# A change to a kernel

A Trainium2 kernel in Tile. Each change is traced through the code before it is run; then its result is given, and at the end why.

## The inputs

From the reference program:

~~~python
D_MODEL = 1024
BATCH = 1
SEQ = 256
DEPTH = 2
HEAD_DIM = 64
ROPE_THETA = 10000.0
BLOCK = 128
LN_EPS = 1e-5
POOL_WINDOWS = (2, 4, 8, 16)
POOL_GROUP = 64
POOL_WIDTH = len(POOL_WINDOWS) * POOL_GROUP
SWA_WINDOW = 128
SWA_Q_HEADS = 12
SWA_KV_HEADS = 4
SWA_Q_DIM = SWA_Q_HEADS * HEAD_DIM
SWA_KV_DIM = SWA_KV_HEADS * HEAD_DIM
DIL_PAIRS = ((128, 1), (512, 4), (2048, 16))
DIL_Q_HEADS = 8
DIL_KV_HEADS = 2
DIL_Q_DIM = DIL_Q_HEADS * HEAD_DIM
DIL_KV_DIM = DIL_KV_HEADS * HEAD_DIM
DIL_GROUP_IN = DIL_Q_DIM + 2 * DIL_KV_DIM
CONV_WIDTH = 512
CONV_K = 3
D_FF = 2816
N_EXPERTS = 8
TOP_K = 2
D_FF_EXPERT = 3584
MOE_BLOCK = 256
ALPHA = (2 * DEPTH) ** 0.25
BETA = (8 * DEPTH) ** -0.25
N_EVEN = (DEPTH + 1) // 2
N_ODD = DEPTH // 2
EVEN_IN = POOL_WIDTH + SWA_Q_DIM + 2 * SWA_KV_DIM
EVEN_MIX = POOL_WIDTH + SWA_Q_DIM
C_IN = len(DIL_PAIRS) * DIL_GROUP_IN
ODD_IN = C_IN + 3 * CONV_WIDTH
ODD_MIX = DIL_Q_DIM + CONV_WIDTH
~~~

The reference program's inputs, by name, type and shape:

~~~text
x: float32 [1, 256, 1024]
positions: int32 [1, 256]
ln_w: float32 [2, 2, 1024]
ln_b: float32 [2, 2, 1024]
even_w_in: float32 [1, 1024, 1536]
pool_w: float32 [1, 4, 64, 64]
pool_scale: float32 [1, 256]
swa_sinks: float32 [1, 12]
even_w_out: float32 [1, 1024, 1024]
ffn_w_gate: float32 [1, 1024, 2816]
ffn_w_up: float32 [1, 1024, 2816]
ffn_w_down: float32 [1, 2816, 1024]
odd_w_in: float32 [1, 1024, 3840]
conv_w: float32 [1, 3, 512]
odd_w_out: float32 [1, 1024, 1024]
router_w: float32 [1, 1024, 8]
moe_w_gate: float32 [1, 8, 1024, 3584]
moe_w_up: float32 [1, 8, 1024, 3584]
moe_w_down: float32 [1, 8, 3584, 1024]
~~~

## The kernel

This version passes the check below. Parts that the changes do not touch are left out, as marked.

~~~python
from contextlib import ExitStack
import numpy as np
import concourse.bass as bass
import concourse.tile as tile
from concourse import mybir
from concourse._compat import with_exitstack
from concourse.bass import ds
F32 = mybir.dt.float32
F32R = mybir.dt.float32r
BF16 = mybir.dt.bfloat16
I32 = mybir.dt.int32
AF = mybir.ActivationFunctionType
OP = mybir.AluOpType
AX = mybir.AxisListType
PSUM = bass.MemoryType.PSUM
T, D, HD = 256, 1024, 64
KC = D // 128
ALPHA = float((2 * 2) ** 0.25)
LN_EPS = 1e-5
F_DENSE, F_MOE, NE = 2816, 3584, 8
NFC = F_DENSE // 128
NCH = F_MOE // 512
PIECE = 2048
EVEN_PIECES, FFN_PIECES, ODD_PIECES = 10, NFC + NFC // 2, 19
MOE_BASE = EVEN_PIECES + FFN_PIECES + ODD_PIECES
OUT_BASE = MOE_BASE - 4
PER_EXPERT = NCH * 6
NPIECES = MOE_BASE + NE * PER_EXPERT + 6
NEG = -1e30
DILS = (1, 4, 16)
RAW1, RAW2, RAW3, AHEAD, HALVED = 2, 3, 6, 3, MOE_BASE + 4
FILL = [-2, -1, 0, 2, 7, 9]
LIMIT, UFROM = 6, 1
KEEP, FINE = (15, 15, 5, 8), 10
C_ID, C_IOTA, C_INV, C_RANK, C_FOLD, C_END = 0, 128, 256, 288, 296, 304
B_ID, B_TRI, B_ONE, B_MASK = 0, 128, 256, 384
M_EVA, M_EVB, M_ODA, M_ODB, M_END = 0, 128, 384, 768, 1536
def f32_consts():
    c = np.zeros((128, C_END), np.float32)
    c[:, C_ID:C_IOTA] = np.eye(128)
    c[:, C_IOTA:C_INV] = np.arange(128)
    c[:, C_INV:C_RANK] = np.float32(10000.0) ** (-np.arange(32, dtype=np.float32) / np.float32(32))
    c[:, C_RANK:C_FOLD] = 8 - np.arange(8)
    c[:16, C_FOLD:C_END] = np.tile(np.eye(8), (2, 1))
    return c
def bf16_consts():
    i = np.arange(128)[:, None]
    j = np.arange(128)[None, :]
    c = np.zeros((128, B_MASK + M_END), np.float32)
    c[:, B_ID:B_TRI] = np.eye(128)
    c[:, B_TRI:B_ONE] = i < j
    c[:, B_ONE:B_MASK] = 1.0
    m = c[:, B_MASK:]
    m[:, M_EVA:M_EVB] = np.where(j <= i, 0, NEG)
    m[:, M_EVB:M_EVB + 128] = np.where(i + 128 - j <= 127, 0, NEG)
    m[:, M_EVB + 128:M_ODA] = np.where(j <= i, 0, NEG)
    for g, dil in enumerate(DILS):
        own = np.where((j <= i) & ((i - j) % dil == 0), 0, NEG)
        d = i + 128 - j
        m[:, M_ODA + g * 128:M_ODA + g * 128 + 128] = own
        m[:, M_ODB + g * 256:M_ODB + g * 256 + 128] = np.where((d % dil == 0) & (d // dil <= 128), 0, NEG)
        m[:, M_ODB + g * 256 + 128:M_ODB + g * 256 + 256] = own
    return c
def windows():
    c = np.zeros((128, 4, 384), np.float32)
    s = np.arange(128)[:, None]
    for g, w in enumerate((2, 4, 8, 16)):
        for lo, hi, s0, t0 in ((0, 256, 0, 0), (256, 384, 128, 128)):
            t = np.arange(hi - lo)[None, :] + t0
            lag = t - s - s0
            mean = np.float32(1) / np.minimum(t + 1, w).astype(np.float32)
            c[:, g, lo:hi] = np.where((lag >= 0) & (lag < w), mean, 0) - (lag == 0)
    return c
@with_exitstack
def trunk(ctx, tc, stream, x_tok, x_t, pos, ln_w, ln_b, pool_bd, pool_sc, sinks, conv_w, router, cf, cb, windows,
          out, taps={}):
    nc = tc.nc
    def tap(name, ap):
        if name in taps:
            nc.gpsimd.dma_start(taps[name], ap)
    consts = ctx.enter_context(tc.tile_pool(name="consts", bufs=1))
    small = ctx.enter_context(tc.tile_pool(name="small", bufs=2))
    big = ctx.enter_context(tc.tile_pool(name="big", bufs=1))
    wsp = ctx.enter_context(tc.tile_pool(name="wsp", bufs=AHEAD + 1))
    wlp = ctx.enter_context(tc.tile_pool(name="wlp", bufs=AHEAD))
    raw1 = ctx.enter_context(tc.tile_pool(name="raw1", bufs=RAW1))
    early = ctx.enter_context(ExitStack())
    ep = early.enter_context(tc.tile_pool(name="early", bufs=1))
    ps1 = ctx.enter_context(tc.tile_pool(name="ps1", bufs=4, space=PSUM))
    wide = ctx.enter_context(ExitStack())
    ps2 = None
    def open_wide(pair):
        nonlocal ps2
        wide.close()
        ps2 = wide.enter_context(tc.tile_pool(name="ps2", bufs=2 if pair else 4, space=PSUM))
    def bank():
        return ps1.tile([128, 512], F32, name="bank")
    def bank2():
        return ps2.tile([128, 1024], F32, name="bank2")
    def acc():
        return ps2.tile([128, 512], F32, name="acc")
    def acc2():
        return [acc(), acc()]
    def big_tile(tag, pool=big):
        return pool.tile([128, KC * T], F32R, name=tag)
    def tok(i):
        return slice(i * 128, (i + 1) * 128)
    def split(hi, lo, src):
        nc.scalar.copy(hi, src)
        nc.vector.tensor_sub(lo, src, hi.bitcast(F32))
    class Weights:
        def __init__(self):
            self.order = list(range(MOE_BASE + 4))
            for s in range(1, NE * NCH):
                self.order += [MOE_BASE + 6 * s + j for j in range(6)]
            self.order += [MOE_BASE + 6 * NE * NCH + j for j in (4, 5)]
            self.raw, self.split, self.owner = {}, {}, {}
            self.free = {(raw1, "raw"): RAW1}
            self.held = 0
            self.limit = LIMIT
            self.taken = self.used = 0
            self.at_hi = self.at_lo = (0, 0)
        def slot(self, dt=F32):
            pool = next(p for p in self.free if self.free[p])
            self.free[pool] -= 1
            return pool, pool[0].tile([128, PIECE], dt, name="raw", tag=pool[1])
        def load(self):
            k = len(self.owner)
            self.owner[k], self.raw[k] = self.slot()
            self.fetch(k, range(2))
        def fetch(self, k, parts, of=2):
            w = PIECE // of
            for q in parts:
                c = slice(q * w, (q + 1) * w)
                nc.sync.dma_start(self.raw[k][:, c], stream[self.order[k]][:, c])
        def top_up(self):
            while len(self.owner) < len(self.order) and sum(self.free.values()) > self.held:
                self.load()
        def lend(self, tag):
            self.free[big, tag] = 1
            self.top_up()
        def hold(self, n):
            self.held += n
            self.top_up()
        def borrow(self):
            self.held -= 1
            return self.slot(F32R)
        def give_back(self, pool):
            self.free[pool] += 1
            self.top_up()
        def units(self, k):
            if k == 0:
                return 4
            return 2 if k < HALVED or k >= len(self.order) - FINE else 1
        def cut(self, at):
            k, q = at
            w = PIECE // self.units(k)
            return slice(q * w, (q + 1) * w)
        def step(self, at):
            k, q = at
            return (k, q + 1) if q + 1 < self.units(k) else (k + 1, 0)
        def hi(self, ahead=AHEAD):
            k, q = self.at_hi
            if k not in self.raw or k - self.used > ahead or k >= self.limit:
                return False
            if q == 0:
                self.split[k] = [wsp.tile([128, PIECE], F32R, name="wh"), None]
            c = self.cut(self.at_hi)
            nc.scalar.copy(self.split[k][0][:, c], self.raw[k][:, c])
            self.at_hi = self.step(self.at_hi)
            return True
        def lo(self):
# ... lines 173 to 175 left out
            if q == 0:
                if k == MOE_BASE - 1:
                    wl = big_tile("xth")
                else:
                    wl = (ep if k < OUT_BASE and k % 4 == 3 else wlp).tile([128, PIECE], F32R, name="wl")
# ... lines 181 to 188 left out
            return True
        def pump(self, n=1, full=False):
            for _ in range(n):
                self.hi(AHEAD if full else AHEAD - 1)
                k = self.at_lo[0]
                if k - self.used < AHEAD - 1 if k >= MOE_BASE else self.step(self.at_lo) != self.at_hi:
                    self.lo()
        def take(self, n):
            while self.at_lo <= (self.taken, self.units(self.taken) - 1):
                if self.at_lo == self.at_hi:
                    assert self.hi()
                assert self.lo()
            wh, wl = self.split[self.taken]
            self.taken += 1
            if n is None:
                return wh, wl
            return (wh.rearrange("p (k n) -> p k n", n=n), wl.rearrange("p (k n) -> p k n", n=n))
        def drop(self, pump=1):
            self.split.pop(self.used)
            if self.used == MOE_BASE - 1:
                self.lend("xth")
            self.used += 1
            self.pump(pump * self.units(self.used))
    dummy = consts.tile([128, 1], F32, name="dummy")
    def warm(func, after):
        nc.scalar.activation(dummy, after[:, :1], func, bias=eps, scale=0.0)
    def mm3(o, ah, al, bh, bl, start, stop):
        nc.tensor.matmul(o, ah, bh, start=start, stop=False)
        nc.tensor.matmul(o, al, bh, start=False, stop=False)
        nc.tensor.matmul(o, ah, bl, start=False, stop=stop)
    def keep(n):
        b = bank()
        for _ in range(n):
            nc.tensor.matmul(b[:, :384], identb, cbf, start=True, stop=True)
    W = Weights()
    x = consts.tile([128, 2, D], F32, name="x")
    cst = consts.tile([128, C_END], F32, name="cst")
    cbf = consts.tile([128, B_MASK], BF16, name="cbf")
    masks = ep.tile([128, M_END], BF16, name="masks")
    identf = cst[:, C_ID:C_IOTA]
    identb = cbf[:, B_ID:B_TRI]
    posi = small.tile([128, 2], I32, name="posi")
    psc = small.tile([128, 2], F32, name="psc")
    pbd = ep.tile([128, 2, 128], F32, name="pbd")
    snk = ep.tile([128, 12], F32, name="snk")
    nsnk = ep.tile([128, 12], F32, name="nsnk")
    cw = ep.tile([128, 4, 3], F32, name="cw")
    rw = consts.tile([128, KC, NE], F32, name="rw")
    eps = consts.tile([128, 1], F32, name="eps")
    xth, xtl = [big_tile(t).rearrange("p (k t) -> p k t", t=T) for t in ("xth", "xtl")]
    mh, ml = [big_tile(t).rearrange("p (k t) -> p k t", t=T) for t in ("mh", "ml")]
    ones_row = consts.tile([1, 128], F32, name="ones_row")
    nc.vector.memset(eps, LN_EPS)
    nc.vector.memset(ones_row, 1.0)
    def rope(pool, src, i, heads, is_q):
        n = heads * HD
        t = 3 if is_q else 0
        s4 = src.rearrange("p (h a f) -> p h a f", a=2, f=32)
        r = pool.tile([128, 512], F32, name="rope_r", tag="p")
        w = pool.tile([128, 512], F32, name="rope_w", tag="pt")
        r4 = r[:, :n].rearrange("p (h a f) -> p h a f", a=2, f=32)
        w4 = w[:, :n].rearrange("p (h a f) -> p h a f", a=2, f=32)
        nc.vector.tensor_mul(r4, s4, tab[:, i, t, None, None, :].to_broadcast([128, heads, 2, 32]))
        for a in range(2):
            nc.vector.tensor_mul(w4[:, :, a], s4[:, :, 1 - a],
                                 tab[:, i, t + 2 - a, None, :].to_broadcast([128, heads, 32]))
        nc.vector.tensor_add(r[:, :n], r[:, :n], w[:, :n])
        return r[:, :n].rearrange("p (h d) -> p h d", d=HD)
    def split_q(pool, q, heads):
        qs = pool.tile([128, 8, 2, HD], F32R, name="qs")
        split(qs[:, :heads, 0], qs[:, :heads, 1], q)
        return qs
    def flip_q(qs, i, heads, qt, h0):
        for c in range(0, heads, 4):
            b = bank()
            for h in range(4):
                nc.tensor.transpose(b[:, h * 128:(h + 1) * 128],
                                    qs[:, c + h].rearrange("p a d -> p (a d)").bitcast(F32), identf)
            nc.scalar.copy(qt[:, h0 + c:h0 + c + 4, tok(i)], b.rearrange("p (h t) -> p h t", t=128))
    def split_k(pool, k, heads):
        ks = pool.tile([128, 2, heads, 2, HD], F32R, name="ks")
        kb = k[:, :, None, :].to_broadcast([128, heads, 2, HD])
        split(ks[:, 0, :heads], ks[:, 1, :heads], kb)
        return ks
    def flip_k(ks, i, heads, kth, ktl, h0):
        for s, dst in enumerate((kth, ktl)):
            b = bank()
            for h in range(heads):
                nc.tensor.transpose(b[:, h * 128:(h + 1) * 128],
                                    ks[:, s, h].rearrange("p a d -> p (a d)").bitcast(F32), identf)
            nc.scalar.copy(dst[:, h0:h0 + heads, tok(i)],
                           b[:, :heads * 128].rearrange("p (h t) -> p h t", t=128))
    def mix_scale(pool, o, rden, heads):
        os = pool.tile([128, heads * HD], F32, name="o_sb", bufs=1)
        for src, c, n in o:
            nc.vector.tensor_mul(os[:, c:c + n].rearrange("p (h d) -> p h d", d=HD),
                                 src.rearrange("p (h d) -> p h d", d=HD),
                                 rden[:, c // HD:(c + n) // HD, None].to_broadcast([128, n // HD, HD]))
        return os
    def mix_flip(os, i, heads):
        for c in range(0, heads // 2, 4):
            m = min(4, heads // 2 - c)
            b = bank()
            for k in range(m):
                nc.tensor.transpose(b[:, k * 128:(k + 1) * 128], os[:, (c + k) * 128:(c + k + 1) * 128], identf)
            split(mh[:, c:c + m, tok(i)], ml[:, c:c + m, tok(i)],
                  b[:, :m * 128].rearrange("p (k t) -> p k t", t=128))
    def load_ln(layer, which, wb=None):
        if wb is None:
            wb = ep.tile([128, 2, D], F32, name="ln_wb")
        for a, src in enumerate((ln_w, ln_b)):
            row = src[layer, which]
            nc.sync.dma_start(wb[:, a], bass.AP(tensor=row.tensor, offset=row.offset, ap=[[0, 128], [1, D]]))
        return wb
    class Norm:
        def __init__(self, i, wb):
            self.i, self.wb = i, wb
            self.st = small.tile([128, 2, 6], F32, name="ln_st")
        def add(self, h, o):
            z = x[:, self.i, h * 512:(h + 1) * 512]
            nc.vector.scalar_tensor_tensor(z, z, ALPHA, o, op0=OP.mult, op1=OP.add)
            self.stat(h)
        def stat(self, h):
            nc.vector.bn_stats(self.st[:, h], x[:, self.i, h * 512:(h + 1) * 512])
        def finish(self):
            self.mv = small.tile([128, 2], F32, name="ln_mv")
            nc.vector.bn_aggr(self.mv, self.st)
            self.rs = small.tile([128, 1], F32, name="ln_rs")
            nc.scalar.activation(self.rs, self.mv[:, 1:2], AF.Sqrt, bias=eps)
        def centre(self, m):
            z = x[:, self.i, m]
            nc.vector.scalar_tensor_tensor(z, z, self.mv[:, 0:1], self.wb[:, 0, m], op0=OP.subtract, op1=OP.mult)
        def invert(self):
            nc.vector.reciprocal(self.rs, self.rs)
        def scale(self, m):
            z = x[:, self.i, m]
            nc.vector.scalar_tensor_tensor(z, z, self.rs, self.wb[:, 1, m], op0=OP.mult, op1=OP.add)
        def chunk(self, c):
            m = slice(c * 128, c * 128 + 256)
            self.centre(m)
            if c == 0:
                self.invert()
            self.scale(m)
        def flip(self, c):
            b = bank()
            for k in range(2):
                nc.tensor.transpose(b[:, k * 128:(k + 1) * 128],
                                    x[:, self.i, (c + k) * 128:(c + k + 1) * 128], identf)
            src = b[:, :256].rearrange("p (k t) -> p k t", t=128)
            hi, lo = xth[:, c:c + 2, tok(self.i)], xtl[:, c:c + 2, tok(self.i)]
            nc.scalar.copy(hi, src)
            self.late = lambda: nc.vector.tensor_sub(lo, src, hi.bitcast(F32))
        def to_xt(self):
            self.finish()
            for c in range(0, KC, 2):
                self.chunk(c)
                if c:
                    self.late()
                yield
                self.flip(c)
            self.late()
            yield
    def advance(gen, n=1):
        for _ in range(n):
            if gen is not None:
                next(gen, None)
    def finish(gen):
        for _ in gen:
            pass
    def proj_tok(o, piece, i, k0):
        wh, wl = piece
        for k in range(wh.shape[1]):
            mm3(o, xth[:, k0 + k, tok(i)], xtl[:, k0 + k, tok(i)], wh[:, k], wl[:, k],
                k0 + k == 0, k0 + k == KC - 1)
    def proj_feat(p, spread=False):
        wh, wl = p
        b = [bank(), bank()] if spread else [bank()] * 2
        o = [b[c][:, c * T:(c + 1) * T] for c in range(2)]
        steps = [(c, k) for k in range(KC) for c in range(2)] if spread else \
                [(c, k) for c in range(2) for k in range(KC)]
        for c, k in steps:
            s = slice(c * 128, (c + 1) * 128)
            mm3(o[c], wh[:, k, s], wl[:, k, s], xth[:, k], xtl[:, k], k == 0, k == KC - 1)
        return o
# ... lines 373 to 375 left out
        def mm(o, q, i, ks=range(4)):
            wh, wl = pieces[q]
            for k in ks:
                kk = 4 * (q % 2) + k
                mm3(o[q // 2], mh[:, kk, tok(i)], ml[:, kk, tok(i)], wh[:, k], wl[:, k], kk == 0, kk == KC - 1)
# ... lines 381 to 389 left out
    def pipeline(units, stages, after, fill=None):
        n, d = len(units), len(stages)
        live = [None] * n
        for t in range(n + d - 1):
            for s, stage in enumerate(stages):
                u = t - s
                if 0 <= u < n:
                    live[u] = stage(units[u], live[u])
                    if s == 0 and fill is not None:
                        fill(u)
                    if s == d - 1:
                        after(u)
    with tc.tile_pool(name="tmpp", bufs=1, side="right") as tmpp:
        xraw = tmpp.tile([128, KC, T], F32, name="xraw")
        def load_x(c):
            nc.sync.dma_start(xraw[:, c:c + 2], x_t[:, c:c + 2])
        def split_x(c):
            split(xth[:, c:c + 2], xtl[:, c:c + 2], xraw[:, c:c + 2])
        spin = tmpp.tile([128, 512], BF16, name="spin")
        nc.vector.memset(spin, 0.0)
        b = bank()
        for _ in range(KEEP[3]):
            nc.tensor.matmul(b, spin[:, :128], spin, start=True, stop=True)
        for k in range(2):
            W.owner[k], W.raw[k] = W.slot()
        load_x(0)
        W.fetch(0, range(0, 2), 4)
# ... lines 417 to 419 left out
        W.fetch(1, range(0, 1))
        load_x(6)
        W.fetch(1, range(1, 2))
        nc.sync.dma_start(cst, cf)
        nc.sync.dma_start(posi, pos)
        nc.gpsimd.dma_start(cbf, cb[:, :B_MASK])
        nc.gpsimd.dma_start(masks, cb[:, B_MASK:])
        for c in range(0, KC, 2):
            split_x(c)
            for _ in range(2 if c < 4 else 1):
                W.hi()
                W.lo()
        tab = ep.tile([128, 2, 6, 32], F32, name="tab")
        posf = tmpp.tile([128, 2], F32, name="posf")
        nc.vector.tensor_copy(posf, posi)
        ang = tmpp.tile([128, 2, 32], F32, name="ang")
        for i in range(2):
            nc.vector.tensor_scalar(ang[:, i], cst[:, C_INV:C_RANK], posf[:, i:i + 1], None, op0=OP.mult)
        turn = tmpp.tile([128, 2, 32], F32, name="turn")
        nc.vector.tensor_scalar(turn, ang, float(np.float32(1 / (2 * np.pi))), None, op0=OP.mult)
        nc.vector.tensor_scalar(turn, turn, 12582912.0, None, op0=OP.add)
        nc.vector.tensor_scalar(turn, turn, -12582912.0, None, op0=OP.add)
        for part in (-6.28125, -0.0019350051879882812, -3.019916050561733e-07):
            nc.vector.scalar_tensor_tensor(ang, turn, part, ang, op0=OP.mult, op1=OP.add)
        nc.vector.tensor_scalar(ang, ang, 3.1415925, -3.1415925, op0=OP.min, op1=OP.max)
        nc.scalar.activation(tab[:, :, 1, :], ang, AF.Sin)
        nc.vector.tensor_scalar(turn, ang, -1.0, None, op0=OP.mult)
        nc.vector.tensor_tensor(ang, ang, turn, op=OP.max)
        nc.vector.tensor_scalar(ang, ang, -1.0, float(np.float32(np.pi / 2)), op0=OP.mult, op1=OP.add)
        nc.scalar.activation(tab[:, :, 0, :], ang, AF.Sin)
        warm(AF.Exp, tab[:, 0, 0])
        nc.vector.tensor_scalar(tab[:, :, 2, :], tab[:, :, 1, :], -1.0, None, op0=OP.mult)
        nc.vector.tensor_scalar(tab[:, :, 3:6, :], tab[:, :, 0:3, :], HD ** -0.5, None, op0=OP.mult)
        W.hi(), W.hi(), W.lo(), W.lo()
        open_wide(False)
        kvb = acc2()
        for j in range(2):
# ... lines 457 to 459 left out
            W.drop(0)
    nc.sync.dma_start(pbd, pool_bd)
    nc.sync.dma_start(psc, pool_sc)
    nc.sync.dma_start(snk, bass.AP(tensor=sinks.tensor, offset=sinks.offset, ap=[[0, 128], [1, 12]]))
    nc.sync.dma_start(cw, conv_w)
    nc.sync.dma_start(rw, router)
    nc.sync.dma_start(x, x_tok.rearrange("(i p) d -> p i d", p=128))
    with tc.tile_pool(name="ev1", bufs=1) as e1, tc.tile_pool(name="ev2", bufs=2) as e2:
        wb = load_ln(0, 0)
        win = e1.tile([128, 4, 384], F32, name="win")
        nc.sync.dma_start(win, windows)
        qt = e1.tile([128, 12, T], F32R, name="qt")
        kth = e1.tile([128, 4, T], F32R, name="kth")
        ktl = e1.tile([128, 4, T], F32R, name="ktl")
        v = e1.tile([128, 2, 4, HD], F32, name="v")
# ... lines 475 to 501 left out
        u_tok = e1.tile([128, 2, T], F32, name="u_tok")
        dif = e1.tile([128, 2 * T], F32, name="dif")
        pool_w = W.take(256)
        def ev_fill(u):
            if u < 2:
                flip_q(qs[u], u, 4, qt, 8)
                b = bank()
                proj_tok(b[:, :256], pool_w, u, 0)
                nc.scalar.copy(u_tok[:, u], b[:, :256])
                if u == 1:
                    W.drop(0)
        nc.vector.tensor_scalar(nsnk, snk, -1.0, None, op0=OP.mult)
        nms, dens = [[e2.tile([128, 12], F32, name=f"{nm}{i}", bufs=1) for i in range(2)] for nm in ("nm", "den")]
        outs, mixes = {}, {}
        def ev_scores(un, _):
# ... lines 517 to 531 left out
            p = e2.tile([128, 4, 256], F32, name="p", tag="p")
# ... lines 533 to 537 left out
        def ev_flip(un, p):
            i, hq = un
            pt = e2.tile([128, 8, 128], F32, name="pt", tag="pt")
            for c in range(i + 1):
                pb = bank()
                for j in range(4):
                    a, k = divmod(4 * c + j, i + 1)
                    nc.tensor.transpose(pb[:, j * 128:(j + 1) * 128], p[:, a, k * 128:(k + 1) * 128], identf)
                eng = nc.vector.tensor_copy if c == 0 else nc.scalar.copy
                eng(pt[:, 4 * c:4 * c + 4].rearrange("p c t -> p (c t)"), pb)
            return pt
        def ev_values(un, pt):
            i, hq = un
            if hq == 0:
                outs[i] = [bank(), bank()]
            for a in range(4):
                h = 4 * hq + a
                o = outs[i][h // 8][:, h % 8 * HD:h % 8 * HD + HD]
                for k in range(i + 1):
                    nc.tensor.matmul(o, pt[:, a * (i + 1) + k], v[:, k, h // 3], start=k == 0, stop=k == i)
        def ev_after(u):
            if u % 3 == 2:
                i = u // 3
                es = e2.tile([128, 12], F32, name="es")
# ... lines 562 to 577 left out
            if u == 4:
# ... lines 579 to 582 left out
                pm = e1.tile([128, 2, T], F32, name="pm")
# ... lines 584 to 630 left out
    with tc.tile_pool(name="ffn", bufs=3) as fp:
# ... lines 632 to 634 left out
        def down(f, p, i, h):
            hh, hl = hs[f]
            n = slice(h * 512, (h + 1) * 512)
            mm3(o[i][h], hh[:, tok(i)], hl[:, tok(i)], p[0][:, f % 2, n], p[1][:, f % 2, n],
                f == 0, f == NFC - 1)
        def glu(b, i):
            sg = fp.tile([128, 128], F32, name="sgt", bufs=4)
            nc.scalar.activation(sg, b[:, :128], AF.Silu)
            nc.vector.tensor_mul(sg, sg, b[:, 128:256])
            return sg
        def flip_glu(pair):
            b = bank()
            for i, sg in enumerate(pair):
                nc.tensor.transpose(b[:, tok(i)], sg, identf)
            hh = fp.tile([128, T], F32R, name="hh", bufs=9)
            hl = fp.tile([128, T], F32R, name="hl", bufs=9)
            split(hh, hl, b[:, :T])
            hs.append((hh, hl))
        def part(p, ks):
            return [t[:, ks] for t in p]
# ... lines 655 to 693 left out
        for f in range(2, NFC):
# ... lines 695 to 699 left out
            sg = fp.tile([128, T], F32, name="sg")
            nc.scalar.activation(sg, g[0], AF.Silu)
            nc.vector.tensor_mul(sg, sg, g[1])
            hh = fp.tile([128, T], F32R, name="hh", bufs=9)
            hl = fp.tile([128, T], F32R, name="hl", bufs=9)
# ... lines 705 to 714 left out
        last = [W.take(D) for _ in range(2)]
# ... lines 716 to 733 left out
    with tc.tile_pool(name="od1", bufs=1) as e1, tc.tile_pool(name="od2", bufs=2) as e2:
        qt = e1.tile([128, 3, 8, T], F32R, name="qt")
        kth = e1.tile([128, 6, T], F32R, name="kth")
        ktl = e1.tile([128, 6, T], F32R, name="ktl")
        v = e1.tile([128, 2, 6, HD], F32, name="v")
        open_wide(False)
        late = []
        def ropes(i, g, kvb, qb):
            c = i * 256
            nc.scalar.copy(v[:, i, 2 * g:2 * g + 2].rearrange("p h d -> p (h d)"), kvb[:, c + 128:c + 256])
            ks = split_k(e2, rope(e2, kvb[:, c:c + 128], i, 2, False), 2)
            late.append(lambda: flip_k(ks, i, 2, kth, ktl, 2 * g))
            qs = split_q(e2, rope(e2, qb[i], i, 8, True), 8)
            late.append(lambda: flip_q(qs, i, 8, qt[:, g], 0))
# ... lines 748 to 785 left out
        def od_fill(u):
# ... lines 787 to 790 left out
            for f in (2 * FILL.index(u), 2 * FILL.index(u) + 1):
                if f % 3 == 0:
                    conv[0] = e2.tile([128, 3, T], F32, name="cv", tag="qs")
                t = conv[0][:, f % 3]
                nc.scalar.copy(t, b[f % 2])
                if f % 3 == 2:
# ... lines 797 to 799 left out
                    y = e2.tile([128, T], F32, name="cvy", bufs=1)
# ... lines 801 to 815 left out
        nms, dens = [[e2.tile([128, 8], F32, name=f"{nm}{i}", bufs=1) for i in range(2)] for nm in ("nm", "den")]
        outs, mixes = {}, {}
        def od_scores(un, _):
# ... lines 819 to 831 left out
            p = e2.tile([128, 3, 256], F32, name="p", tag="p")
            nc.scalar.activation(p[:, :, :nk], s3, AF.Exp, bias=nm[:, h:h + 1], accum_out=dens[i][:, h:h + 1])
            return p
        def blocks(i):
            return [(g, k) for g in range(3) for k in range(i + 1)]
        def od_flip(un, p):
            i, h = un
            pt = e2.tile([128, 6, 128], F32, name="pt", tag="pt")
            for c in range(0, 3 * (i + 1), 3):
                pb = bank()
                for j, (g, k) in enumerate(blocks(i)[c:c + 3]):
                    nc.tensor.transpose(pb[:, j * 128:(j + 1) * 128], p[:, g, k * 128:(k + 1) * 128], identf)
                eng = nc.vector.tensor_copy if c == 0 else nc.scalar.copy
                eng(pt[:, c:c + 3].rearrange("p c t -> p (c t)"), pb[:, :384])
            return pt
        def od_values(un, pt):
            i, h = un
            if h == 0:
                outs[i] = bank()
            for j, (g, k) in enumerate(blocks(i)):
                nc.tensor.matmul(outs[i][:, h * HD:(h + 1) * HD], pt[:, j], v[:, k, 2 * g + h // 4],
                                 start=j == 0, stop=j == 3 * (i + 1) - 1)
        def od_after(u):
            if u % 8 == 7:
                i = u // 8
                nc.vector.reciprocal(dens[i], dens[i])
                mixes[i] = mix_scale(e2, [(outs[i], 0, 512)], dens[i], 8)
            if u == 8:
                mix_flip(mixes[0], 0, 8)
            W.pump()
# ... lines 862 to 866 left out
    raw2 = ctx.enter_context(tc.tile_pool(name="raw2", bufs=RAW2, side="right"))
    rt = ctx.enter_context(tc.tile_pool(name="rt", bufs=1, side="right"))
    ln2 = ctx.enter_context(ExitStack())
    lp = ln2.enter_context(tc.tile_pool(name="ln2", bufs=1, side="right"))
    wb = load_ln(1, 0, lp.tile([128, 2, D], F32, name="ln_wb"))
    early.close()
    raw3 = ctx.enter_context(tc.tile_pool(name="raw3", bufs=RAW3))
    W.free[raw2, "raw"], W.free[raw3, "raw"] = RAW2, RAW3
    W.hold(2)
    mm, na, nb, oa, ob = proj_out(wb, lambda: None)
    ctx.enter_context(tc.manual_schedule())
    held = [W.borrow() for _ in range(2)]
    xkh, xkl = [t.rearrange("p (i d) -> p i d", i=2) for _, t in held]
    lgp = bank()
    lg0 = lgp[:, :2 * NE].rearrange("p (i e) -> p i e", e=NE)
    def route(norm, c):
        i = norm.i
        b = bank()
        for k in range(2):
            nc.tensor.transpose(b[:, tok(k)], x[:, i, (c + k) * 128:(c + k + 1) * 128], identf)
        xt = lp.tile([128, 2, 128], F32, name="xt", bufs=3)
        nc.scalar.copy(xt.rearrange("p k t -> p (k t)"), b[:, :256])
        def logits():
            for k in range(2):
                nc.tensor.matmul(lg0[:, i], xt[:, k], rw[:, c + k], start=c + k == 0, stop=c + k == KC - 1)
        return logits
    def split_tokens(i):
        split(xkh[:, i], xkl[:, i], x[:, i])
# ... lines 895 to 941 left out
    for _ in range(4):
        W.hi()
    tap("x3", x)
    if "stop" in taps:
        return
    def small3(name, dt=F32):
        return rt.tile([128, 2, NE], dt, name=name)
    def bc(a):
        return a[:, :, None].to_broadcast([128, 2, NE])
    lg = small3("lg")
    rank = cst[:, None, C_RANK:C_FOLD].to_broadcast([128, 2, NE])
    tops, hots = [], []
    for r in range(2):
        src = lg0 if r == 0 else lg
        m = rt.tile([128, 2], F32, name=f"top{r}")
        nc.vector.tensor_reduce(m, src, axis=AX.X, op=OP.max)
        eq = small3(f"eq{r}")
        nc.vector.tensor_tensor(eq, src, bc(m), op=OP.is_equal)
        nc.vector.tensor_mul(eq, eq, rank)
        best = rt.tile([128, 2], F32, name=f"best{r}")
        nc.vector.tensor_reduce(best, eq, axis=AX.X, op=OP.max)
        hot = small3(f"hot{r}")
        nc.vector.tensor_tensor(hot, eq, bc(best), op=OP.is_equal)
        if r == 0:
            nc.vector.scalar_tensor_tensor(lg, hot, -3.0e38, lg0, op0=OP.mult, op1=OP.add)
        tops.append(m)
        hots.append(hot)
    sel = small3("sel", BF16)
    nc.vector.tensor_add(sel, hots[0], hots[1])
    psb = bank()
    tri, ones = cbf[:, B_TRI:B_ONE], cbf[:, B_ONE:B_MASK]
    nc.tensor.matmul(psb[:, 0:8], tri, sel[:, 0], start=True, stop=True)
    nc.tensor.matmul(psb[:, 8:16], ones, sel[:, 0], start=True, stop=False)
    nc.tensor.matmul(psb[:, 8:16], tri, sel[:, 1], start=False, stop=True)
    nc.tensor.matmul(psb[:, 16:24], ones, sel[:, 0], start=True, stop=False)
    nc.tensor.matmul(psb[:, 16:24], ones, sel[:, 1], start=False, stop=True)
    keep(KEEP[2])
    off = small3("off")
    nc.vector.tensor_scalar(off, sel, -1000.0, 1000.0, op0=OP.mult, op1=OP.add)
    gt = rt.tile([128, 2, 2], F32, name="gt")
    nc.vector.tensor_sub(gt[:, 1], tops[1], tops[0])
    nc.scalar.activation(gt[:, 1], gt[:, 1], AF.Exp)
    warm(AF.Silu, gt[:, 1])
    slot = small3("slot")
    nc.vector.tensor_add(slot, off, psb[:, :16].rearrange("p (i e) -> p i e", e=NE))
    iota = cst[:, C_IOTA:C_INV]
    class Gather:
        def __init__(self, pool, e0, n, base, tiles):
            self.n, w = n, n * 128
            self.w = w
            self.pool = pool
            self.oh = pool.tile([128, 2, n, 128], F32R, name="oh", bufs=1)
            for i in range(2):
                for e in range(n):
                    nc.vector.tensor_scalar(self.oh[:, i, e], iota, slot[:, i, ds(e0 + e, 1)], -float(base),
                                            op0=OP.subtract, op1=OP.is_equal)
            if tiles:
                self.xg = [t.rearrange("p (k s) -> p k s", s=w) for t in tiles]
            else:
                self.xg = [pool.tile([128, KC, w], F32R, name=f"xg{a}", bufs=1) for a in range(2)]
        def half(self, c, a, b, copy):
            w, per = self.w, 512 // self.w
            src = (xkh, xkl)[a]
            for k in range(per):
                for i in range(2):
                    nc.tensor.matmul(b[:, k * w:(k + 1) * w], src[:, i, (c + k) * 128:(c + k + 1) * 128],
                                     self.oh[:, i].rearrange("p e s -> p (e s)"), start=i == 0, stop=i == 1)
            copy(self.xg[a][:, c:c + per], b.rearrange("p (k s) -> p k s", s=w))
        def part(self, c):
            self.half(c, 0, bank(), nc.scalar.copy)
            self.half(c, 1, bank(), nc.vector.tensor_copy)
        def back(self):
            n = self.n
            b = bank()
            for e in range(n):
                for i in range(2):
                    c = e * 2 + i
                    nc.tensor.transpose(b[:, c * 128:(c + 1) * 128], self.oh[:, i, e].bitcast(F32), identf)
            self.oht = self.pool.tile([128, n, 2, 128], F32R, name="oht", bufs=1)
            nc.scalar.copy(self.oht, b[:, :n * 256].rearrange("p (e i t) -> p e i t", e=n, i=2))
    def half_proj(b, p, j, xh, xl):
        for k in range(4):
            kk = 4 * j + k
            mm3(b, xh[:, kk], xl[:, kk], p[0][:, k], p[1][:, k], kk == 0, kk == KC - 1)
    def flip_h(pool, h):
        b = bank()
        for k in range(4):
            nc.tensor.transpose(b[:, k * 128:(k + 1) * 128], h[:, k * 128:(k + 1) * 128], identf)
        hh = pool.tile([128, 4, 128], F32R, name="hh")
        hl = pool.tile([128, 4, 128], F32R, name="hl")
        split(hh, hl, b.rearrange("p (k t) -> p k t", t=128))
        return hh, hl
    def down_half(y, ht, j, n, p):
        if j == 0 or len(y) == 2:
            p = [t.rearrange("p (k n) -> p k n", n=512) if j == 0 else
                 t.rearrange("p (g k n) -> p k g n", g=2, n=256) for t in p]
            groups = [(y[j], p)]
        else:
            p = [t.rearrange("p (g k n) -> p g k n", g=2, n=256) for t in p]
            groups = [(y[1 + g][:, :256], [t[:, g] for t in p]) for g in range(2)]
        for o, (ph, pl) in groups:
            for c in range(4):
                mm3(o, ht[0][:, c], ht[1][:, c], ph[:, c], pl[:, c], n == 0 and c == 0, n == NCH - 1 and c == 3)
            yield
    def split_y(yh, yl, y):
        for h in range(2):
            m = slice(h * 512, (h + 1) * 512)
            split(yh[:, m], yl[:, m], y[h])
    def combine(ys, oht, gcol):
        yh, yl = ys
        for i in range(2):
            for h in range(2):
                m = slice(h * 512, (h + 1) * 512)
                b = bank()
                nc.tensor.matmul(b, oht[:, i], yh[:, m], start=True, stop=False)
                nc.tensor.matmul(b, oht[:, i], yl[:, m], start=False, stop=True)
                nc.vector.scalar_tensor_tensor(x[:, i, m], b, gcol(i), x[:, i, m], op0=OP.mult, op1=OP.add)
    ln2.close()
    moe = ctx.enter_context(ExitStack())
    m2 = moe.enter_context(tc.tile_pool(name="mo2", bufs=2, side="right"))
    ga = Gather(m2, 0, 2, 0, [big_tile(t) for t in ("mh", "ml")])
# ... lines 1063 to 1069 left out
    most = rt.tile([128, 1], F32, name="most")
    nc.vector.tensor_reduce(most, psb[:, 16:24], axis=AX.X, op=OP.max)
    mosti = rt.tile([128, 1], I32, name="mosti")
# ... lines 1073 to 1075 left out
    def gates():
        nc.vector.tensor_scalar(gt[:, 0], gt[:, 1], 1.0, None, op0=OP.add)
        nc.vector.reciprocal(gt[:, 0], gt[:, 0])
        nc.vector.tensor_mul(gt[:, 1], gt[:, 1], gt[:, 0])
        nc.vector.tensor_mul(gate, hots[0], bc(gt[:, 0]))
        nc.vector.tensor_mul(hots[1], hots[1], bc(gt[:, 1]))
        nc.vector.tensor_add(gate, gate, hots[1])
        nc.scalar.activation(x, x, AF.Copy, scale=ALPHA)
    def spread(a, h):
        m = slice(h * 512, (h + 1) * 512)
        b = bank()
        nc.tensor.matmul(b, ones_row, rows[:, a, m], start=True, stop=True)
        nc.scalar.copy(wb[:, a, m], b)
# ... lines 1089 to 1091 left out
    for e, n in [(e, n) for e in range(NE) for n in range(NCH)]:
        xh, xl = [t[:, :, tok(e % 2)] for t in gathers[e // 2].xg]
        gu = []
        for a in range(2):
# ... lines 1096 to 1100 left out
            if a == 0:
                h = m2.tile([128, 512], F32, name="h", bufs=1)
# ... lines 1103 to 1128 left out
        if prev is not None:
            finish(down_half(y, pht, 1, pn, W.take(None)))
            W.drop()
            if pn == NCH - 1:
                yb = W.borrow()
                yh, yl = yb[1][:, :D], yb[1][:, D:]
                split_y(yh, yl, y)
                todo = ((yh, yl), gathers[pe // 2].oht[:, pe % 2], lambda i, pe=pe: gate[:, i, pe:pe + 1])
        prev = (e, n, ht)
        if (e, n) == (NE - 2, 0):
            rows = big_tile("mh").bitcast(F32)[:1].rearrange("p (a d) -> p a d", a=2)
            for a, src in enumerate((ln_w, ln_b)):
                nc.sync.dma_start(rows[:, a], src[1, 1][None, :])
            wb = big_tile("ml").bitcast(F32).rearrange("p (a d) -> p a d", a=2)
        if (e, n) == (5, NCH - 1):
            for pool, _ in held:
                W.give_back(pool)
        if e % 4 == 1 and n == 1:
            W.hold(2)
        if n == 3:
            W.hold(1)
        if e and e % 4 == 0 and n == 0:
            for pool, _ in lent:
                W.give_back(pool)
    st = rt.tile([128, 2, 4, 6], F32, name="st")
    yb = W.borrow()
    yh, yl = yb[1][:, :D], yb[1][:, D:]
    e, n, ht = prev
    oht = gathers[e // 2].oht[:, e % 2]
    def stats(c, w):
        for q in range(c // 256, (c + w) // 256):
            for i in range(2):
                nc.vector.bn_stats(st[:, i, q], x[:, i, q * 256:(q + 1) * 256])
    def merge(c, w):
        m = slice(c, c + w)
        for i in range(2):
            b = bank()
            nc.tensor.matmul(b[:, :w], oht[:, i], yh[:, m], start=True, stop=False)
            nc.tensor.matmul(b[:, :w], oht[:, i], yl[:, m], start=False, stop=True)
            nc.vector.scalar_tensor_tensor(x[:, i, m], b[:, :w], gate[:, i, e:e + 1], x[:, i, m],
                                           op0=OP.mult, op1=OP.add)
        stats(c, w)
# ... lines 1171 to 1173 left out
    last = down_half(y, ht, 1, n, W.take(None))
    parts = [slice(512, 768), slice(768, D)]
    next(last)
    merge(0, 512)
    split(yh[:, parts[0]], yl[:, parts[0]], y[1][:, :256])
    next(last)
    split(yh[:, parts[1]], yl[:, parts[1]], y[2][:, :256])
    warm(AF.Sqrt, ht[0][:, 0].bitcast(F32))
# ... lines 1182 to 1184 left out
    moe.close()
    with tc.If(nmost > 128), tc.tile_pool(name="ov", bufs=1) as ov:
        with tc.For_i(0, NE, 1) as e:
            ga = Gather(ov, e, 1, 128, None)
            for c in range(0, KC, 4):
                ga.part(c)
            ga.back()
            y = acc2()
            def get(w, at):
                raw = raw2.tile([128, PIECE], F32, name="raw", tag="raw")
                wh = wsp.tile([128, PIECE], F32R, name="wh")
                wl = wlp.tile([128, PIECE], F32R, name="wl")
                nc.sync.dma_start(raw, stream[ds(e * PER_EXPERT + at, 1)])
                split(wh, wl, raw)
                return [t.rearrange("p (k n) -> p k n", n=w) if w else t for t in (wh, wl)]
            for n in range(NCH):
                at = MOE_BASE + 6 * n
                b = [bank(), bank()]
                for j in range(4):
                    half_proj(b[j // 2], get(512, at + j), j % 2, ga.xg[0], ga.xg[1])
                h = ov.tile([128, 512], F32, name="h")
# ... lines 1206 to 1210 left out
            yb = raw1.tile([128, PIECE], F32R, name="raw", tag="raw")
# ... lines 1212 to 1217 left out
        norm.st = st[:, norm.i]
# ... lines 1219 to 1229 left out
def pack(w, n):
    k, c = w.shape
    per = PIECE // n
    v = w.reshape(k // (128 * per), per, 128, c // n, n)
    return v.transpose(3, 0, 2, 1, 4).reshape(-1, 128, PIECE)
# ... lines 1235 to 1237 left out
    at = 0
    def put(v):
        nonlocal at
        s[at:at + len(v)] = v
        at += len(v)
# ... lines 1243 to 1301 left out
def kernel(**inputs):
# ... lines 1303 to 1307 left out
    args = [nc.dram_tensor(k, a.shape, mybir.dt.from_np(a.dtype), kind="ExternalInput").ap()
            for k, a in arrays.items()]
    o = nc.dram_tensor("out_0_dram", (1, T, D), F32, kind="ExternalOutput").ap()
# ... lines 1311 to 1315 left out
~~~

## The check

Each version is built for the chip and then run in the instruction-level simulator with its race detector on. The run must end, and the outputs must be finite and agree with the reference within bounds. A version can fail by a data race, a semaphore race, a deadlock, NaN or inf, wrong values, a read of memory that it has not written, or a refusal by the build. The simulator fills memory that was never written with NaN and refuses most reads of bytes that still belong to an earlier tile. Tile gives a tile its slot at its first write; tiles of one tag take their slots in the order in which the code first writes them, while other ready work may be reordered; a deadlock over slots is found when the kernel is built.

## Change 1, to the kernel above

~~~diff
--- before.py
+++ after.py
@@ -28,20 +28,18 @@
 NPIECES = MOE_BASE + NE * PER_EXPERT + 6
 NEG = -1e30
 DILS = (1, 4, 16)
-RAW1, RAW2, RAW3, AHEAD, HALVED = 2, 3, 6, 3, MOE_BASE + 4
+RAW1, RAW2, RAW3, AHEAD, HALVED = 2, 3, 7, 3, MOE_BASE + 4
 FILL = [-2, -1, 0, 2, 7, 9]
 LIMIT, UFROM = 6, 1
 KEEP, FINE = (15, 15, 5, 8), 10
-C_ID, C_IOTA, C_INV, C_RANK, C_FOLD, C_END = 0, 128, 256, 288, 296, 304
-B_ID, B_TRI, B_ONE, B_MASK = 0, 128, 256, 384
+C_ID, C_RANK, C_INV, C_END = 0, 128, 136, 168
+B_ID, B_TRI, B_ONE, B_IOTA, B_MASK = 0, 128, 256, 384, 512
 M_EVA, M_EVB, M_ODA, M_ODB, M_END = 0, 128, 384, 768, 1536
 def f32_consts():
     c = np.zeros((128, C_END), np.float32)
-    c[:, C_ID:C_IOTA] = np.eye(128)
-    c[:, C_IOTA:C_INV] = np.arange(128)
-    c[:, C_INV:C_RANK] = np.float32(10000.0) ** (-np.arange(32, dtype=np.float32) / np.float32(32))
-    c[:, C_RANK:C_FOLD] = 8 - np.arange(8)
-    c[:16, C_FOLD:C_END] = np.tile(np.eye(8), (2, 1))
+    c[:, C_ID:C_RANK] = np.eye(128)
+    c[:, C_INV:C_END] = np.float32(10000.0) ** (-np.arange(32, dtype=np.float32) / np.float32(32))
+    c[:, C_RANK:C_INV] = 8 - np.arange(8)
     return c
 def bf16_consts():
     i = np.arange(128)[:, None]
@@ -49,7 +47,8 @@
     c = np.zeros((128, B_MASK + M_END), np.float32)
     c[:, B_ID:B_TRI] = np.eye(128)
     c[:, B_TRI:B_ONE] = i < j
-    c[:, B_ONE:B_MASK] = 1.0
+    c[:, B_ONE:B_IOTA] = 1.0
+    c[:, B_IOTA:B_MASK] = np.arange(128)
     m = c[:, B_MASK:]
     m[:, M_EVA:M_EVB] = np.where(j <= i, 0, NEG)
     m[:, M_EVB:M_EVB + 128] = np.where(i + 128 - j <= 127, 0, NEG)
@@ -120,8 +119,8 @@
             self.limit = LIMIT
             self.taken = self.used = 0
             self.at_hi = self.at_lo = (0, 0)
-        def slot(self, dt=F32):
-            pool = next(p for p in self.free if self.free[p])
+        def slot(self, dt=F32, last=False):
+            pool = [p for p in self.free if self.free[p]][-1 if last else 0]
             self.free[pool] -= 1
             return pool, pool[0].tile([128, PIECE], dt, name="raw", tag=pool[1])
         def load(self):
@@ -144,7 +143,7 @@
             self.top_up()
         def borrow(self):
             self.held -= 1
-            return self.slot(F32R)
+            return self.slot(F32R, True)
         def give_back(self, pool):
             self.free[pool] += 1
             self.top_up()
@@ -222,10 +221,11 @@
             nc.tensor.matmul(b[:, :384], identb, cbf, start=True, stop=True)
     W = Weights()
     x = consts.tile([128, 2, D], F32, name="x")
-    cst = consts.tile([128, C_END], F32, name="cst")
-    cbf = consts.tile([128, B_MASK], BF16, name="cbf")
+    cst = consts.tile([128, C_INV], F32, name="cst")
+    iota = consts.tile([128, B_MASK - B_IOTA], BF16, name="iota")
+    cbf = ep.tile([128, B_IOTA], BF16, name="cbf")
     masks = ep.tile([128, M_END], BF16, name="masks")
-    identf = cst[:, C_ID:C_IOTA]
+    identf = cst[:, C_ID:C_RANK]
     identb = cbf[:, B_ID:B_TRI]
     posi = small.tile([128, 2], I32, name="posi")
     psc = small.tile([128, 2], F32, name="psc")
@@ -233,13 +233,10 @@
     snk = ep.tile([128, 12], F32, name="snk")
     nsnk = ep.tile([128, 12], F32, name="nsnk")
     cw = ep.tile([128, 4, 3], F32, name="cw")
-    rw = consts.tile([128, KC, NE], F32, name="rw")
     eps = consts.tile([128, 1], F32, name="eps")
     xth, xtl = [big_tile(t).rearrange("p (k t) -> p k t", t=T) for t in ("xth", "xtl")]
     mh, ml = [big_tile(t).rearrange("p (k t) -> p k t", t=T) for t in ("mh", "ml")]
-    ones_row = consts.tile([1, 128], F32, name="ones_row")
     nc.vector.memset(eps, LN_EPS)
-    nc.vector.memset(ones_row, 1.0)
     def rope(pool, src, i, heads, is_q):
         n = heads * HD
         t = 3 if is_q else 0
@@ -420,10 +417,13 @@
         W.fetch(1, range(0, 1))
         load_x(6)
         W.fetch(1, range(1, 2))
-        nc.sync.dma_start(cst, cf)
+        nc.sync.dma_start(cst, cf[:, :C_INV])
+        inv = tmpp.tile([128, C_END - C_INV], F32, name="inv")
+        nc.sync.dma_start(inv, cf[:, C_INV:])
         nc.sync.dma_start(posi, pos)
-        nc.gpsimd.dma_start(cbf, cb[:, :B_MASK])
+        nc.gpsimd.dma_start(cbf, cb[:, :B_IOTA])
         nc.gpsimd.dma_start(masks, cb[:, B_MASK:])
+        nc.gpsimd.dma_start(iota, cb[:, B_IOTA:B_MASK])
         for c in range(0, KC, 2):
             split_x(c)
             for _ in range(2 if c < 4 else 1):
@@ -434,7 +434,7 @@
         nc.vector.tensor_copy(posf, posi)
         ang = tmpp.tile([128, 2, 32], F32, name="ang")
         for i in range(2):
-            nc.vector.tensor_scalar(ang[:, i], cst[:, C_INV:C_RANK], posf[:, i:i + 1], None, op0=OP.mult)
+            nc.vector.tensor_scalar(ang[:, i], inv, posf[:, i:i + 1], None, op0=OP.mult)
         turn = tmpp.tile([128, 2, 32], F32, name="turn")
         nc.vector.tensor_scalar(turn, ang, float(np.float32(1 / (2 * np.pi))), None, op0=OP.mult)
         nc.vector.tensor_scalar(turn, turn, 12582912.0, None, op0=OP.add)
@@ -462,7 +462,6 @@
     nc.sync.dma_start(psc, pool_sc)
     nc.sync.dma_start(snk, bass.AP(tensor=sinks.tensor, offset=sinks.offset, ap=[[0, 128], [1, 12]]))
     nc.sync.dma_start(cw, conv_w)
-    nc.sync.dma_start(rw, router)
     nc.sync.dma_start(x, x_tok.rearrange("(i p) d -> p i d", p=128))
     with tc.tile_pool(name="ev1", bufs=1) as e1, tc.tile_pool(name="ev2", bufs=2) as e2:
         wb = load_ln(0, 0)
@@ -869,6 +868,11 @@
     ln2 = ctx.enter_context(ExitStack())
     lp = ln2.enter_context(tc.tile_pool(name="ln2", bufs=1, side="right"))
     wb = load_ln(1, 0, lp.tile([128, 2, D], F32, name="ln_wb"))
+    rw = lp.tile([128, KC, NE], F32, name="rw")
+    nc.sync.dma_start(rw, router)
+    cbf = lp.tile([128, B_IOTA], BF16, name="cbf")
+    nc.gpsimd.dma_start(cbf, cb[:, :B_IOTA])
+    identb = cbf[:, B_ID:B_TRI]
     early.close()
     raw3 = ctx.enter_context(tc.tile_pool(name="raw3", bufs=RAW3))
     W.free[raw2, "raw"], W.free[raw3, "raw"] = RAW2, RAW3
@@ -944,21 +948,21 @@
     tap("x3", x)
     if "stop" in taps:
         return
-    def small3(name, dt=F32):
-        return rt.tile([128, 2, NE], dt, name=name)
+    def small3(name, dt=F32, pool=rt):
+        return pool.tile([128, 2, NE], dt, name=name)
     def bc(a):
         return a[:, :, None].to_broadcast([128, 2, NE])
-    lg = small3("lg")
-    rank = cst[:, None, C_RANK:C_FOLD].to_broadcast([128, 2, NE])
+    lg = small3("lg", pool=lp)
+    rank = cst[:, None, C_RANK:C_INV].to_broadcast([128, 2, NE])
     tops, hots = [], []
     for r in range(2):
         src = lg0 if r == 0 else lg
         m = rt.tile([128, 2], F32, name=f"top{r}")
         nc.vector.tensor_reduce(m, src, axis=AX.X, op=OP.max)
-        eq = small3(f"eq{r}")
+        eq = small3(f"eq{r}", pool=lp)
         nc.vector.tensor_tensor(eq, src, bc(m), op=OP.is_equal)
         nc.vector.tensor_mul(eq, eq, rank)
-        best = rt.tile([128, 2], F32, name=f"best{r}")
+        best = lp.tile([128, 2], F32, name=f"best{r}")
         nc.vector.tensor_reduce(best, eq, axis=AX.X, op=OP.max)
         hot = small3(f"hot{r}")
         nc.vector.tensor_tensor(hot, eq, bc(best), op=OP.is_equal)
@@ -966,17 +970,17 @@
             nc.vector.scalar_tensor_tensor(lg, hot, -3.0e38, lg0, op0=OP.mult, op1=OP.add)
         tops.append(m)
         hots.append(hot)
-    sel = small3("sel", BF16)
+    sel = small3("sel", BF16, lp)
     nc.vector.tensor_add(sel, hots[0], hots[1])
     psb = bank()
-    tri, ones = cbf[:, B_TRI:B_ONE], cbf[:, B_ONE:B_MASK]
+    tri, ones = cbf[:, B_TRI:B_ONE], cbf[:, B_ONE:B_IOTA]
     nc.tensor.matmul(psb[:, 0:8], tri, sel[:, 0], start=True, stop=True)
     nc.tensor.matmul(psb[:, 8:16], ones, sel[:, 0], start=True, stop=False)
     nc.tensor.matmul(psb[:, 8:16], tri, sel[:, 1], start=False, stop=True)
     nc.tensor.matmul(psb[:, 16:24], ones, sel[:, 0], start=True, stop=False)
     nc.tensor.matmul(psb[:, 16:24], ones, sel[:, 1], start=False, stop=True)
     keep(KEEP[2])
-    off = small3("off")
+    off = small3("off", pool=lp)
     nc.vector.tensor_scalar(off, sel, -1000.0, 1000.0, op0=OP.mult, op1=OP.add)
     gt = rt.tile([128, 2, 2], F32, name="gt")
     nc.vector.tensor_sub(gt[:, 1], tops[1], tops[0])
@@ -984,7 +988,6 @@
     warm(AF.Silu, gt[:, 1])
     slot = small3("slot")
     nc.vector.tensor_add(slot, off, psb[:, :16].rearrange("p (i e) -> p i e", e=NE))
-    iota = cst[:, C_IOTA:C_INV]
     class Gather:
         def __init__(self, pool, e0, n, base, tiles):
             self.n, w = n, n * 128
@@ -995,10 +998,7 @@
                 for e in range(n):
                     nc.vector.tensor_scalar(self.oh[:, i, e], iota, slot[:, i, ds(e0 + e, 1)], -float(base),
                                             op0=OP.subtract, op1=OP.is_equal)
-            if tiles:
-                self.xg = [t.rearrange("p (k s) -> p k s", s=w) for t in tiles]
-            else:
-                self.xg = [pool.tile([128, KC, w], F32R, name=f"xg{a}", bufs=1) for a in range(2)]
+            self.xg = [t.rearrange("p (k s) -> p k s", s=w) for t in tiles]
         def half(self, c, a, b, copy):
             w, per = self.w, 512 // self.w
             src = (xkh, xkl)[a]
@@ -1136,13 +1136,14 @@
                 todo = ((yh, yl), gathers[pe // 2].oht[:, pe % 2], lambda i, pe=pe: gate[:, i, pe:pe + 1])
         prev = (e, n, ht)
         if (e, n) == (NE - 2, 0):
+            pool, tag = held[0][0]
+            aux = pool.tile([128, PIECE], F32, name="aux", tag=tag)
+            ones_row = aux[:1, :128]
+            nc.vector.memset(ones_row, 1.0)
             rows = big_tile("mh").bitcast(F32)[:1].rearrange("p (a d) -> p a d", a=2)
             for a, src in enumerate((ln_w, ln_b)):
                 nc.sync.dma_start(rows[:, a], src[1, 1][None, :])
             wb = big_tile("ml").bitcast(F32).rearrange("p (a d) -> p a d", a=2)
-        if (e, n) == (5, NCH - 1):
-            for pool, _ in held:
-                W.give_back(pool)
         if e % 4 == 1 and n == 1:
             W.hold(2)
         if n == 3:
@@ -1150,7 +1151,7 @@
         if e and e % 4 == 0 and n == 0:
             for pool, _ in lent:
                 W.give_back(pool)
-    st = rt.tile([128, 2, 4, 6], F32, name="st")
+    st = aux[:, 256:304].rearrange("p (i q s) -> p i q s", i=2, q=4)
     yb = W.borrow()
     yh, yl = yb[1][:, :D], yb[1][:, D:]
     e, n, ht = prev
@@ -1185,7 +1186,8 @@
     moe.close()
     with tc.If(nmost > 128), tc.tile_pool(name="ov", bufs=1) as ov:
         with tc.For_i(0, NE, 1) as e:
-            ga = Gather(ov, e, 1, 128, None)
+            xb = raw1.tile([128, PIECE], F32R, name="raw", tag="raw")
+            ga = Gather(ov, e, 1, 128, [xb[:, :KC * 128], xb[:, KC * 128:]])
             for c in range(0, KC, 4):
                 ga.part(c)
             ga.back()
~~~

### Trace

1. The diff, hunk by hunk.
- `RAW3` goes 6→7, one more 8192 B slot. The constant tables are repacked and iota moves to `cb`.
- `slot(last)`: `borrow` now takes the last pool with a free count.
- `cst` shrinks to 136 columns. `iota` is a new BF16 tile in `consts`. `cbf` moves to `ep`. `rw` and `ones_row` leave `consts`.
- Start: `inv` in `tmpp`, three gpsimd loads.
- Before `early.close()`: `rw`, a second `cbf` and `identb` in `lp`.
- Router: `lg`, `eq`, `best`, `sel`, `off` move to `lp`.
- `Gather` always takes `tiles`.
- At (6,0): `aux` on the tag of `held[0]`, with a VectorE memset. The give-back of `held` at (5,6) is removed.
- `st` becomes `aux[:, 256:304]`.
- The `If` gets `xb` in `raw1`.

2. Do the constants line up? `cf` has 168 columns: identity 0:128, rank 128:136, inv 136:168. `cst` takes `cf[:, :C_INV]` (136 wide) and `inv` takes the last 32. `rank` reads 128:136. `cb` has 512+1536 columns: `cbf` 0:384, `iota` 384:512, `masks` from 512. `keep` multiplies into `b[:, :384]` with a 384-wide `cbf`. `ones` is 256:384. All shapes agree.

3. Is BF16 `iota` legal and exact? Its load is on `nc.gpsimd`, the queue that may cast. The integers 0..127 are exact in bf16. VectorE computes in fp32, so `iota - slot == -base` gives the same one-hot. There is one fp32 pointer scalar, read at its own dtype. This closes.

4. Are the moved tiles read after their pool closes? `cbf` and `identb` are rebound before `early.close()`, and the closure `keep` sees the new names. `keep(KEEP[2])`, the `psb` matmuls, `off` and `slot` all come before `ln2.close()`. `rw` is loaded before `route`. After the close, `gates` reads `gt`, `hots` and `gate`, and `Gather` reads `slot`; the printed ones stay in `rt`. Lines 1063–1069 are left out, so a `keep` call there cannot be checked.

5. Space in the expert phase, bytes per partition, with 32 B padding.
- 8192 B slots: big 4, wsp 4, wlp 3, raw1 2, raw2 3, raw3 7, so 23 × 8192 = 188416.
- `consts`: 8192+544+256+32+32 = 9056.
- `small`: 2 × (32+32+64+32+32) = 384.
- `rt`: 32+32+64+64+32+64+32+32, plus 64 for `gate`, = 416.
- `mo2`: `oh` 2048, `oht` 2048, `h` 2048, `hh` and `hl` 2×2048 each, = 14336.

The total is 212608 against about 212,800 (the skill's about 208 KiB), leaving about 200 B. The `lp` phase needs 8192+3072+256+768 plus about 350 = 12640, and `ov` needs 8192, both below 14336. The printed tiles fit, with almost no margin; the skill gives the limit only approximately.

6. Which tag does `aux` take? In `W.free`, raw1 stands before raw2 and raw2 before raw3. `W.hold(2)` calls `top_up`, which loads from the first free pool until two counts remain. Those two are raw3's. Both `held` tiles, `xkh` and `xkl`, therefore sit in raw3, and `aux` asks raw3 for a slot without touching `W.free`.

7. Are the `held` slots free by (6,0)? `Gather.half` reads `src = (xkh, xkl)[a]`. The overflow block calls `ga.part(c)` directly after building its `Gather`, with no printed reload or rebinding of those names. A tile is released after all its accessors, so both stay live until the `If`, whether or not it is taken at run time. `aux` cannot inherit the slot of `held[0]`; it needs another of the seven.

8. Is another raw3 slot free at that point? The `held` count runs as follows.
- (5,1): +2, borrowed for the gather of experts 6 and 7, which is read at (6,0).
- (5,3): +1.
- (6,0): `yb = W.borrow()` for expert 5, a few lines above the memset, brings it to 0.

`top_up` loops while `sum(self.free.values()) > self.held`, and about 14 chunks × 6 pieces were still to come at (5,6), so the stream has not ended. Every free count is 0. Raw3 holds `xkh`, `xkl` and five tiles that are lent tiles, `yb` or raw pieces not yet split. The count's return in `lo` is left out (lines 181–188).

9. What frees one of those five? A raw piece is released after its `hi` copy on ScalarE and its low part, which by the form of `split` is a VectorE subtract. `yb` is released after `combine`, which is only queued in `todo`. Lent tiles last to the end. For a piece still counted, the subtract is written after `nc.vector.memset(ones_row, 1.0)`. That memset is the first write of `aux`, so it is the instruction that waits for the slot. The section runs under `tc.manual_schedule()`, and the Trainium skill, "PSUM — Partial Sum Buffer", states that the VectorE queue is strict FIFO. With code order kept, the memset waits for a release that needs a VectorE instruction queued behind it. Later raw3 loads also follow `aux` in tag order. This is a slot cycle, found at build.

10. What went with the removed block? The give-back overstated raw3 by two, but the extra tiles were first written by `nc.sync.dma_start`. A load waiting there is freed by splits of older pieces on other engines. The new unaccounted tile moves that wait onto the engine that performs the release. The cycle opens only if the scheduler lifts later subtracts past the memset.

11. Remaining places. `ones_row` is `aux[:1, :128]`, fp32 in SBUF, written before `rows` exists and so before `spread`. `st` covers 48 = 2×4×6 columns, disjoint from 0:128, and `stats` writes q = 0..3 before the norm reads them. `xb` splits into two 1024-column halves with s = 128; `part` has per = 4 and c = 0, 4, covering k = 0..7. `xb` and `yb` need both raw1 slots in the loop; `held` and `aux` are in raw3, so both are available.

12. Weighing. Constants, operands and lifetimes close on the printed lines. Two build-time risks remain. Space fits by about 200 B on the printed tiles, so a refusal is possible but not shown. The slot wait of steps 7–9 follows from printed lines: `xkh` is live into the `If`, raw3 is full at (6,0), and the memset stands ahead of the releasing subtracts. It ranks first. The forecast is a deadlock over raw3 slots reported at build, with a pass if VectorE work is reordered there.

Verdict before the run: it deadlocks (chance of passing: 36 in 100).

### Result

The version deadlocked.

~~~text
DeadlockException: Deadlock detected!
Tile raw_11608 (needed by I-11609, InstTensorCopy from kernel.py::108) is waiting for a slot of tag 'raw' (without tag= or offset=, a tile's tag is its name) of pool 'raw3' (bufs=7); all of that tag's slots are held by aux_10669, raw_10179, raw_11516, raw_11557, raw_11605, raw_4588, raw_4589.
Tile raw_11630 (needed by I-11631, InstDMACopy from kernel.py::134) is waiting for a slot of tag 'raw' (without tag= or offset=, a tile's tag is its name) of pool 'raw1' (bufs=2); all of that tag's slots are held by raw_11426, raw_11449.
If the tiles on a line above must be live at the same time, raise bufs= for their tag or give some of them another tag.
  line 1313, in kernel: with tile.TileContext(nc) as tc:
~~~

## Trying a fix

Steps 6 to 8 see that `aux` goes outside `W.free`; step 9 blames the wrong wait. The message lists `aux_10669` as a holder, so its memset got a slot. What waits is `raw_11608`, for the ScalarE copy of `split`: a borrowed F32R tile, by its number likely expert 6's `yb`. From (6,0) raw3 needs seven counted tiles plus `aux`, eight for seven slots. `raw_4588` and `raw_4589`, the held `xkh` and `xkl`, live into the `If`. The uncounted `aux` took the place of one counted tile, and `raw_11605`, likely a load just before the borrow, took the last slot; its split follows the blocked copy. The raw1 line, `raw_11630`, is a load stuck behind this. The change added `aux` without a count. One repair is to reserve its slot, in raw3: `borrow` at (6,0) could return raw1, both of whose slots the `If` needs.

~~~diff
--- before.py
+++ after.py
@@ -876,5 +876,5 @@
     early.close()
     raw3 = ctx.enter_context(tc.tile_pool(name="raw3", bufs=RAW3))
-    W.free[raw2, "raw"], W.free[raw3, "raw"] = RAW2, RAW3
+    W.free[raw2, "raw"], W.free[raw3, "raw"] = RAW2, RAW3 - 1
     W.hold(2)
     mm, na, nb, oa, ob = proj_out(wb, lambda: None)
~~~

The stream and its borrowers now count six raw3 slots and `aux` has the seventh, so neither the memset at (6,0) nor a later `yb` waits for a split behind it. The count matches the old `RAW3` of 6, so the prefetch should keep enough loaded pieces. No space is added. The remaining risk is a fault in left-out lines or in the `If` that the deadlock hid, such as a use of `cbf` after `ln2.close()`. Chance of passing: 80 in 100.

The patched version passed the check.

The run confirms that reserving one raw3 count for `aux` ends the deadlock; the patched version was not run on a chip. The patch cures the fault. The stream and borrowers still count only six raw3 slots, so a part of what the change set out to do is given back. That `raw_11608` is expert 6's `yb`, that `raw_11605` is a load whose split follows the blocked copy, and that a borrow could return raw1 rest on left-out lines.

## Why change 1 failed

The rule comes from the message: a tile needs one of its tag's `bufs` slots, whatever `W.free` says. The Trainium skill, "PSUM — Partial Sum Buffer", states that the ScalarE queue is strict FIFO. A stream piece is released only after its `hi` copy, likely queued there behind the blocked write.

Before the change there was no `aux`, and `W.hold(1)` at `n == 3` reserved the count of each `yb`. Why the removed give-back of `held` did no harm there is not shown by the printed lines.

The build yields no program.

On a chip. The build stops while the instructions are being ordered, so no program exists and nothing reaches a chip.

The trace in hindsight. The right fault was found but placed at the wrong instruction. Steps 6 and 7 decided it: `aux` takes an uncounted raw3 slot while `xkh` stays live.

Step 9's "the memset waits for a release that needs a VectorE instruction queued behind it" is false. The memset got its slot. Step 10's "The cycle opens only if the scheduler lifts later subtracts past the memset" is false for the same reason: the cycle closed at a later tile. Step 12 repeats the error with "the memset stands ahead of the releasing subtracts". Its "The slot wait of steps 7–9 follows from printed lines" is false too, since step 9 needs the left-out body of `lo`.

Step 8's "Every free count is 0" and step 9's subtract rested on the left-out body of `lo`. Step 10's account of the harmless give-back was a guess.

The second risk, space, is settled: 212608 B recounts, and the patched version passes with `RAW3` 7 and the same pools.

To carry over. Where a kernel keeps its own count of free slots for a tag, check that each new tile on that tag that is live together with counted tiles goes through the count, or that a slot is left out of the count for it. Where the count allows more live tiles than `bufs`, check every later tile of that tag: on an engine that keeps code order, its first write must not stand before the work of that engine that would release a slot for it.
